# Value and recurrent-input projections regrouped into 512-column tiles, with the slab packing, weight prefetch and transposes adjusted to match

A Trainium2 kernel in Tile, reviewed for correctness before it was run.

## The reference

~~~python
import math
import jax, jax.numpy as jnp
from jax import lax
import numpy as np
D_MODEL = 1024
BATCH = 1
SEQ = 256
DEPTH = 2
N_HYB = (DEPTH + 1) // 2
N_REC = DEPTH // 2
NORM_EPS = 1e-6
CONV_K = 4
D_FF = 2816
D_SSM = D_MODEL
SSM_HEAD_DIM = 64
SSM_HEADS = D_SSM // SSM_HEAD_DIM
SSM_GROUPS = 2
SSM_STATE = 128
SSM_CONV_DIM = D_SSM + 2 * SSM_GROUPS * SSM_STATE
SSD_CHUNK = 128
FOX_HEAD_DIM = 128
FOX_HEADS = 8
D_FOX = FOX_HEADS * FOX_HEAD_DIM
Q_BLOCK = 128
HYB_IN = D_SSM + SSM_CONV_DIM + SSM_HEADS + 3 * D_FOX + FOX_HEADS
D_RNN = D_MODEL
RNN_BLOCKS = 8
RNN_BLOCK = D_RNN // RNN_BLOCKS
RG_LRU_C = 8.0
kernel_name = "hybrid_ssd_fox_rglru_macaron_sandwich"
def rms_norm(x, g):
    xf = x.astype(jnp.float32)
    y = xf * lax.rsqrt(jnp.mean(xf * xf, axis=-1, keepdims=True) + NORM_EPS)
    return (y * g.astype(jnp.float32)).astype(x.dtype)
def swiglu(x, w_in, w_out):
    gate, up = jnp.split(x @ w_in, 2, axis=-1)
    return (jax.nn.silu(gate) * up) @ w_out
def causal_conv(x, w, bias):
    s = x.shape[1]
    kw = w.shape[0]
    xp = jnp.pad(x, ((0, 0), (kw - 1, 0), (0, 0)))
    y = xp[:, 0:s] * w[0]
    for k in range(1, kw):
        y = y + xp[:, k:k + s] * w[k]
    return y + bias
def ssd_chunked(xh, dt, a, bm, cm):
    b, s, nh, p = xh.shape
    g, n = bm.shape[-2:]
    kh = nh // g
    c = s // SSD_CHUNK
    X = (xh.astype(jnp.float32) * dt[..., None]).reshape(b, c, SSD_CHUNK, g, kh, p)
    Bc = bm.astype(jnp.float32).reshape(b, c, SSD_CHUNK, g, n)
    Cc = cm.astype(jnp.float32).reshape(b, c, SSD_CHUNK, g, n)
    dA = (dt * a).reshape(b, c, SSD_CHUNK, g, kh).transpose(0, 3, 4, 1, 2)
    a_cs = jnp.cumsum(dA, axis=-1)
    causal = jnp.tril(jnp.ones((SSD_CHUNK, SSD_CHUNK), dtype=bool))
    seg = a_cs[..., :, None] - a_cs[..., None, :]
    L = jnp.exp(jnp.where(causal, seg, -jnp.inf))
    cb = jnp.einsum("bclgn,bcsgn->bgcls", Cc, Bc)
    y_diag = jnp.einsum("bgkcls,bcsgkp->bclgkp", L * cb[:, :, None], X)
    decay_states = jnp.exp(a_cs[..., -1:] - a_cs)
    states = jnp.einsum("bclgn,bgkcl,bclgkp->bcgkpn", Bc, decay_states, X)
    chunk_tot = a_cs[..., -1]
    chunk_cs = jnp.cumsum(chunk_tot, axis=-1)
    cs_prev = chunk_cs - chunk_tot
    seg_c = cs_prev[..., :, None] - chunk_cs[..., None, :]
    strict = jnp.tril(jnp.ones((c, c), dtype=bool), k=-1)
    decay_chunk = jnp.exp(jnp.where(strict, seg_c, -jnp.inf))
    init_states = jnp.einsum("bgkzc,bcgkpn->bzgkpn", decay_chunk, states)
    state_decay_out = jnp.exp(a_cs)
    y_off = jnp.einsum("bclgn,bcgkpn,bgkcl->bclgkp", Cc, init_states, state_decay_out)
    return (y_diag + y_off).reshape(b, s, nh, p)
def forgetting_attention(q, k, v, log_f):
    b, s, h, d = q.shape
    nblk = s // Q_BLOCK
    cum = jnp.cumsum(log_f, axis=1).transpose(0, 2, 1)
    qb = q.reshape(b, nblk, Q_BLOCK, h, d).transpose(1, 0, 2, 3, 4)
    cqb = cum.reshape(b, h, nblk, Q_BLOCK).transpose(2, 0, 1, 3)
    kpos = jnp.arange(s)
    scale = d ** -0.5
    def block(args):
        qi, ci, i = args
        logits = jnp.einsum("bqhd,bkhd->bhqk", qi, k).astype(jnp.float32) * scale
        logits = logits + ci[..., :, None] - cum[:, :, None, :]
        qpos = i * Q_BLOCK + jnp.arange(Q_BLOCK)
        mask = kpos[None, :] <= qpos[:, None]
        probs = jax.nn.softmax(jnp.where(mask, logits, -jnp.inf), axis=-1)
        return jnp.einsum("bhqk,bkhd->bqhd", probs.astype(v.dtype), v)
    out = lax.map(block, (qb, cqb, jnp.arange(nblk)))
    return out.transpose(1, 0, 2, 3, 4).reshape(b, s, h, d)
def hybrid_mixer(h, w_in, conv_w, conv_b, dt_bias, a_log, d_skip, ssm_norm_g, fox_b_f, w_out):
    b, s, _ = h.shape
    sizes = (D_SSM, SSM_CONV_DIM, SSM_HEADS, D_FOX, D_FOX, D_FOX)
    offs = np.cumsum(sizes).tolist()
    z, xbc, dt_raw, q, k, v, f_raw = jnp.split(h @ w_in, offs, axis=-1)
    xbc = jax.nn.silu(causal_conv(xbc, conv_w, conv_b))
    xs, bm, cm = jnp.split(xbc, [D_SSM, D_SSM + SSM_GROUPS * SSM_STATE], axis=-1)
    xh = xs.reshape(b, s, SSM_HEADS, SSM_HEAD_DIM)
    dt = jax.nn.softplus(dt_raw.astype(jnp.float32) + dt_bias.astype(jnp.float32))
    a = -jnp.exp(a_log.astype(jnp.float32))
    y = ssd_chunked(xh, dt, a,
                    bm.reshape(b, s, SSM_GROUPS, SSM_STATE),
                    cm.reshape(b, s, SSM_GROUPS, SSM_STATE))
    y = y + d_skip.astype(jnp.float32)[:, None] * xh.astype(jnp.float32)
    y = y.reshape(b, s, D_SSM) * jax.nn.silu(z.astype(jnp.float32))
    yg = y.reshape(b, s, SSM_GROUPS, D_SSM // SSM_GROUPS)
    yg = yg * lax.rsqrt(jnp.mean(yg * yg, axis=-1, keepdims=True) + NORM_EPS)
    y_ssm = (yg.reshape(b, s, D_SSM) * ssm_norm_g.astype(jnp.float32)).astype(h.dtype)
    log_f = jax.nn.log_sigmoid(f_raw.astype(jnp.float32) + fox_b_f.astype(jnp.float32))
    o = forgetting_attention(q.reshape(b, s, FOX_HEADS, FOX_HEAD_DIM),
                             k.reshape(b, s, FOX_HEADS, FOX_HEAD_DIM),
                             v.reshape(b, s, FOX_HEADS, FOX_HEAD_DIM), log_f)
    o = o.reshape(b, s, D_FOX).astype(h.dtype)
    return jnp.concatenate([y_ssm, o], axis=-1) @ w_out
def rg_lru(x, w_a, b_a, w_x, b_x, lam):
    b, s, d = x.shape
    xb = x.reshape(b, s, RNN_BLOCKS, RNN_BLOCK)
    r = jax.nn.sigmoid((jnp.einsum("bsnj,njk->bsnk", xb, w_a).reshape(b, s, d) + b_a).astype(jnp.float32))
    i = jax.nn.sigmoid((jnp.einsum("bsnj,njk->bsnk", xb, w_x).reshape(b, s, d) + b_x).astype(jnp.float32))
    log_a = RG_LRU_C * r * jax.nn.log_sigmoid(lam.astype(jnp.float32))
    a = jnp.exp(log_a)
    u = jnp.sqrt(-jnp.expm1(2.0 * log_a)) * (i * x.astype(jnp.float32))
    def combine(left, right):
        a1, b1 = left
        a2, b2 = right
        return a1 * a2, a2 * b1 + b2
    _, hs = lax.associative_scan(combine, (a, u), axis=1)
    return hs.astype(x.dtype)
def recurrent_mixer(h, w_in, conv_w, conv_b, w_a, b_a, w_x, b_x, lam, w_out):
    gate, xr = jnp.split(h @ w_in, 2, axis=-1)
    gate = jax.nn.gelu(gate, approximate=True)
    xr = causal_conv(xr, conv_w, conv_b)
    return (rg_lru(xr, w_a, b_a, w_x, b_x, lam) * gate) @ w_out
def setup_inputs(seed: int = 0) -> dict:
    key = jax.random.key(seed)
    ks = jax.random.split(key, 24)
    f32 = jnp.float32
    def nrm(k, shape, scale):
        return jax.random.normal(k, shape, f32) * scale
    def unif(k, shape, lo, hi):
        return jax.random.uniform(k, shape, f32, lo, hi)
    x = nrm(ks[0], (BATCH, SEQ, D_MODEL), 1.0)
    norm_g = 1.0 + nrm(ks[1], (DEPTH, 6, D_MODEL), 0.05)
    ffn_w_in = nrm(ks[2], (DEPTH, 2, D_MODEL, 2 * D_FF), D_MODEL ** -0.5)
    ffn_w_out = nrm(ks[3], (DEPTH, 2, D_FF, D_MODEL), D_FF ** -0.5)
    hyb_w_in = nrm(ks[4], (N_HYB, D_MODEL, HYB_IN), D_MODEL ** -0.5)
    ssm_conv_w = nrm(ks[5], (N_HYB, CONV_K, SSM_CONV_DIM), CONV_K ** -0.5)
    ssm_conv_b = nrm(ks[6], (N_HYB, SSM_CONV_DIM), 0.02)
    dt0 = jnp.exp(unif(ks[7], (N_HYB, SSM_HEADS), math.log(1e-3), math.log(1e-1)))
    ssm_dt_bias = dt0 + jnp.log(-jnp.expm1(-dt0))
    ssm_a_log = jnp.log(unif(ks[8], (N_HYB, SSM_HEADS), 1.0, 16.0))
    ssm_d = 1.0 + nrm(ks[9], (N_HYB, SSM_HEADS), 0.1)
    ssm_norm_g = 1.0 + nrm(ks[10], (N_HYB, D_SSM), 0.05)
    fox_b_f = unif(ks[11], (N_HYB, FOX_HEADS), 1.0, 4.0)
    hyb_w_out = nrm(ks[12], (N_HYB, D_SSM + D_FOX, D_MODEL), (D_SSM + D_FOX) ** -0.5)
    rec_w_in = nrm(ks[13], (N_REC, D_MODEL, 2 * D_RNN), D_MODEL ** -0.5)
    rec_conv_w = nrm(ks[14], (N_REC, CONV_K, D_RNN), CONV_K ** -0.5)
    rec_conv_b = nrm(ks[15], (N_REC, D_RNN), 0.02)
    rec_w_a = nrm(ks[16], (N_REC, RNN_BLOCKS, RNN_BLOCK, RNN_BLOCK), RNN_BLOCK ** -0.5)
    rec_b_a = nrm(ks[17], (N_REC, D_RNN), 0.02)
    rec_w_x = nrm(ks[18], (N_REC, RNN_BLOCKS, RNN_BLOCK, RNN_BLOCK), RNN_BLOCK ** -0.5)
    rec_b_x = nrm(ks[19], (N_REC, D_RNN), 0.02)
    a0 = unif(ks[20], (N_REC, D_RNN), 0.9, 0.999)
    s0 = a0 ** (1.0 / RG_LRU_C)
    rec_lambda = jnp.log(s0) - jnp.log1p(-s0)
    rec_w_out = nrm(ks[21], (N_REC, D_RNN, D_MODEL), D_RNN ** -0.5)
    return {"x": x, "norm_g": norm_g, "ffn_w_in": ffn_w_in, "ffn_w_out": ffn_w_out,
            "hyb_w_in": hyb_w_in, "ssm_conv_w": ssm_conv_w, "ssm_conv_b": ssm_conv_b,
            "ssm_dt_bias": ssm_dt_bias, "ssm_a_log": ssm_a_log, "ssm_d": ssm_d,
            "ssm_norm_g": ssm_norm_g, "fox_b_f": fox_b_f, "hyb_w_out": hyb_w_out,
            "rec_w_in": rec_w_in, "rec_conv_w": rec_conv_w, "rec_conv_b": rec_conv_b,
            "rec_w_a": rec_w_a, "rec_b_a": rec_b_a, "rec_w_x": rec_w_x, "rec_b_x": rec_b_x,
            "rec_lambda": rec_lambda, "rec_w_out": rec_w_out}
def reference(x, norm_g, ffn_w_in, ffn_w_out, hyb_w_in, ssm_conv_w, ssm_conv_b, ssm_dt_bias,
              ssm_a_log, ssm_d, ssm_norm_g, fox_b_f, hyb_w_out, rec_w_in, rec_conv_w, rec_conv_b,
              rec_w_a, rec_b_a, rec_w_x, rec_b_x, rec_lambda, rec_w_out):
    for layer in range(DEPTH):
        g = norm_g[layer]
        h = swiglu(rms_norm(x, g[0]), ffn_w_in[layer, 0], ffn_w_out[layer, 0])
        x = x + 0.5 * rms_norm(h, g[1])
        h = rms_norm(x, g[2])
        if layer % 2 == 0:
            i = layer // 2
            h = hybrid_mixer(h, hyb_w_in[i], ssm_conv_w[i], ssm_conv_b[i], ssm_dt_bias[i],
                             ssm_a_log[i], ssm_d[i], ssm_norm_g[i], fox_b_f[i], hyb_w_out[i])
        else:
            j = layer // 2
            h = recurrent_mixer(h, rec_w_in[j], rec_conv_w[j], rec_conv_b[j], rec_w_a[j], rec_b_a[j],
                                rec_w_x[j], rec_b_x[j], rec_lambda[j], rec_w_out[j])
        x = x + rms_norm(h, g[3])
        h = swiglu(rms_norm(x, g[4]), ffn_w_in[layer, 1], ffn_w_out[layer, 1])
        x = x + 0.5 * rms_norm(h, g[5])
    return x
_drawn_inputs = setup_inputs
def setup_inputs(seed=0):
    import zlib
    import numpy as np
    out = dict(_drawn_inputs(seed))
    spreads = {}
    factors = {'rec_b_a': 30.316, 'rec_b_x': 8.0}
    for name, (base, spread) in spreads.items():
        noise = np.random.default_rng([zlib.crc32(name.encode()), seed]).standard_normal(out[name].shape)
        drawn = base * np.exp(spread * noise) if base else spread * noise
        out[name] = __import__('jax').numpy.asarray(drawn.astype(out[name].dtype))
    for name, factor in factors.items():
        out[name] = (out[name] * factor).astype(out[name].dtype)
    return out
~~~

## The kernel before

This version passed the check below.

Parts that the change does not touch are left out, as marked.

~~~python
from contextlib import ExitStack
import concourse.bass as bass
import concourse.tile as tile
from concourse import mybir
from concourse.masks import make_identity
from concourse._compat import with_exitstack
F32 = mybir.dt.float32
F32R = mybir.dt.float32r
BF16 = mybir.dt.bfloat16
AF = mybir.ActivationFunctionType
ALU = mybir.AluOpType
AX = mybir.AxisListType
PSUM = bass.MemoryType.PSUM
P = 128
NT = 2
DM = 1024
KT = DM // P
DFF = 2816
NF = DFF // P
HEADS = 16
FOX = 8
EPS = 1e-6
NEG = -1e30
SLAB = 1024
NA = 3
BEHIND = 2
DEFER = 7
LATE = {"hyb": 5, "rec": 6}
URGENT = 200
WARM = 5
LOOKAHEAD = {"ffn": 7, "hyb": 6, "rec": 6}
LAG = {"norm": 6.0, "hid0": 8.2, "hid": 6.3, "dtf": 1.3, "gates": 16.5, "cb": 7.0, "ssd0": 5.3, "st": 3.9, "scan": 18.0,
       "gn1": 11.9, "gn2": 8.6, "qk": 2.2, "sm": 8.5, "pt": 2.3, "turn": 2.7, "rnn": 0.3, "conv0": 3.9, "conv1": 2.6}
def ffn_plan(ph):
    if ph:
        plan = [("A", ph, f, t) for t in range(NT) for f in range(NA)]
    else:
        plan = [("A", ph, f, t) for f in range(NA) for t in range(NT)]
    pend, late = list(range(NA)), []
    def out(f):
        plan.append(("O", ph, f, 0))
        if f < NF - DEFER:
            plan.append(("O", ph, f, 1))
        else:
            late.append(f)
    for f in range(NA, NF):
        plan.append(("B", ph, f))
        for _ in range(2 if len(pend) > BEHIND else 1):
            out(pend.pop(0))
        pend.append(f)
# ... lines 51 to 54 left out
    late.append(NF - 1)
    if ph < len(PHASES) - 1:
        return plan + [("O", ph, f, 1) for f in late] + [("END", ph, 1)]
    return plan + [("O", ph, f, 1, h) for h in range(2) for f in late] + [("END", ph, 1)]
def out_plan(ph, n, defer):
    plan = []
    for k in range(n):
        plan.append(("O", ph, k, 0))
        if k < n - defer:
            plan.append(("O", ph, k, 1))
    plan.append(("END", ph, 0))
    return plan + [("O", ph, k, 1) for k in range(n - defer, n)] + [("END", ph, 1)]
def hyb_plan(ph):
    plan = []
    for t in range(NT):
        plan += [("V", ph, c, t) for c in range(3)]
    plan += [("DTF", ph, 0)] + [("V", ph, 3, t) for t in range(NT)]
    plan += [("XBC", ph, c) for c in (8, 9, 10, 11, 0, 1, 2, 3, 4, 5, 6, 7)]
    plan += [("Z", ph, c) for c in range(8)]
    for h in range(FOX):
        plan += [("Q", ph, h), ("K", ph, h)]
    return plan + out_plan(ph, 16, DEFER - 1)
def rec_plan(ph):
    plan = [("RA", ph, c, t) for cs in ((0, 1, 2), (3,)) for t in range(NT) for c in cs]
    plan += [("GATE", ph, n) for n in range(8)]
    return plan + out_plan(ph, 8, DEFER - 1)
def slabs_of(op):
    kind, ph = op[0], op[1]
    if kind in ("A", "B", "V", "RA"):
        return [(kind if kind in ("V", "RA") else "I", ph, op[2], j) for j in range(2)]
    if kind in ("DTF", "XBC", "Z", "Q", "K", "GATE", "O"):
        return [(kind, ph, op[2])]
    return []
PHASES = (("ffn", 0, 0), ("hyb", 0), ("ffn", 0, 1), ("ffn", 1, 0), ("rec", 0), ("ffn", 1, 1))
@with_exitstack
def hybrid_trunk(ctx: ExitStack, tc: tile.TileContext, x_in, norm_g, ffn_in, ffn_out,
                 hyb_cols, hyb_v, hyb_dtf, conv_s, bias_dtf, a_log, d_rep, ssm_g, hyb_out,
                 rec_a, rec_cols, rec_vec, rec_wa, rec_wx, rec_out, out):
    nc = tc.nc
    pe, act, dve, pool, sp = nc.tensor, nc.scalar, nc.vector, nc.gpsimd, nc.sync
    const = ctx.enter_context(tc.tile_pool(name="const", bufs=1))
    res = ctx.enter_context(tc.tile_pool(name="res", bufs=1))
    rawp = ctx.enter_context(tc.tile_pool(name="rawp", bufs=1))
    wp = ctx.enter_context(tc.tile_pool(name="wp", bufs=1))
    work = ctx.enter_context(tc.tile_pool(name="work", bufs=1))
    psr = ctx.enter_context(tc.tile_pool(name="psr", bufs=4, space=PSUM))
    psa = ctx.enter_context(tc.tile_pool(name="psa", bufs=4, space=PSUM))
    ctx.enter_context(tc.manual_schedule(engines={mybir.EngineType.PE}))
    clock, later = [0.0], []
    def mm(ps, lhsT, rhs, start, stop):
        n = 1
        for size in rhs.shape[1:]:
            n *= size
        clock[0] += n * (1 if rhs.dtype == F32R and n >= 256 else 4) / 2400.0
        pe.matmul(ps, lhsT=lhsT, rhs=rhs, start=start, stop=stop)
    def flip(ps, src):
        clock[0] += 0.11
        pe.transpose(ps, src, ident)
    def step(item):
        try:
            item[0] = clock[0] + next(item[1])
        except StopIteration:
            later.remove(item)
    def spawn(gen):
        item = [clock[0], gen]
        later.append(item)
        step(item)
    def catch_up():
        while later:
            item = min(later, key=lambda i: i[0])
            if item[0] > clock[0]:
                break
            step(item)
    def until(done):
        while not done():
            item = min(later, key=lambda i: i[0])
            clock[0] = max(clock[0], item[0])
            step(item)
    def rot():
        return psr.tile([P, 512], F32, name="rot")
    def side():
        return psa.tile([P, 512], F32, name="side")
    start_pool = tc.tile_pool(name="start", bufs=1)
    begin = start_pool.__enter__()
    g_row = begin.tile([P, DM], F32, name="g_row")
    sp.dma_start(g_row[0:32, :], norm_g[0, 0:1, :].broadcast_to([32, DM]))
    xs = [res.tile([P, DM], F32, name=f"x{t}") for t in range(NT)]
    for t in range(NT):
        sp.dma_start(xs[t], x_in[t * P:(t + 1) * P, :])
    ones = const.tile([P, P], F32, name="ones")
    dve.memset(ones, 1.0)
    act.activation(begin.tile([P, 1], F32, name="table"), ones[:, 0:1], func=AF.Silu)
    first = begin.tile([P, P], F32, name="first")
# ... lines 148 to 151 left out
    ident = const.tile([P, P], F32, name="ident")
# ... lines 153 to 157 left out
    for plan in plans:
        for op in plan:
            for key in slabs_of(op):
                if key not in where:
                    where[key] = len(order)
                    order.append(key)
    def slab_src(key):
        kind, ph = key[0], key[1]
        what = PHASES[ph]
        if kind == "I":
            return ffn_in[what[1], what[2], key[2], key[3]]
        if kind == "O":
            if what[0] == "ffn":
                return ffn_out[what[1], what[2], key[2]]
            return (hyb_out if what[0] == "hyb" else rec_out)[key[2]]
        if kind == "V":
            return hyb_v[key[2], key[3]]
        if kind == "DTF":
            return hyb_dtf
        if kind == "RA":
            return rec_a[key[2], key[3]]
        if kind == "GATE":
            return rec_cols[key[2]]
        return hyb_cols[{"Z": 0, "XBC": 8, "Q": 20, "K": 28}[kind] + key[2]]
    def is_late(key):
        what = PHASES[key[1]][0]
        return key[0] == "O" and (what == "ffn" or key[2] >= {"hyb": 16, "rec": 8}[what] - LATE[what])
    split, ready, state = {}, [0], {}
    pools, held_pool = {}, []
    hold, norms, splits = [], set(), []
    def behind(ins, firsts):
        for h in firsts:
            if h.ins.engine == ins.ins.engine:
                tc.add_manual_dep(ins.ins, h.ins.name, mybir.DependencyInfo(
                    mybir.DependencyClass.NoSync, mybir.DependencyReason.DATA), reason="norms and splits in turn")
        return ins
    def prepare(n):
        while ready[0] < min(n, len(order)):
            key = order[ready[0]]
            late = is_late(key)
            if late and key[1] not in pools:
                break
            ready[0] += 1
            src = slab_src(key)
            width = src.shape[1]
            raw = rawp.tile([P, SLAB], F32, name="raw", bufs=4)
            state["load"] = [sp.dma_start(raw[:, 0:width], src)]
            slots = 8 if not late else 7 if PHASES[key[1]][0] == "ffn" else LATE[PHASES[key[1]][0]]
            w = (pools[key[1]] if late else wp).tile([P, 2, SLAB], F32R, name="w", bufs=slots)
            c = slice(0, width)
            splits[:] = [behind(act.copy(w[:, 0, c], raw[:, c]), hold)]
            splits.append(behind(dve.tensor_tensor(w[:, 1, c], raw[:, c], w[:, 0, c].bitcast(F32), op=ALU.subtract), hold))
            split[key] = w
    def slabs(op):
        keys = slabs_of(op)
        if keys:
            if is_late(keys[0]):
                until(lambda: op[1] in pools)
            prepare(max(where[k] for k in keys) + 1 + (0 if norms else LOOKAHEAD[PHASES[op[1]][0]]))
        return [split[k] for k in keys]
    def halves(dst, ps):
        tmp = work.tile([P, 256], F32, name="half", bufs=2)
        act.copy(tmp, ps[:, 256:512])
        dve.tensor_tensor(dst, ps[:, 0:256], tmp, op=ALU.add)
    def mm_wide(ps, steps):
        n = len(steps)
        for k, (sh, sl, mhl, mh) in enumerate(steps):
            wide = lambda: mm(ps, sh, mhl, k == 0, k == n - 1)
            if k < n - 1:
                wide()
            mm(ps[:, 0:256], sl, mh, False, False)
            if k == n - 1:
                wide()
            elif k == n // 2 - 1:
                catch_up()
    def split_to(hi, lo, src):
        return act.copy(hi, src), dve.tensor_tensor(lo, src, hi.bitcast(F32), op=ALU.subtract)
    power = const.tile([P, 1], F32, name="power")
    dve.memset(power, -0.5)
# ... lines 237 to 239 left out
    def g_tile(l, j, name):
        g = work.tile([P, DM], F32, name=name, bufs=1)
        behind(sp.dma_start(g, norm_g[l, j:j + 1, :].broadcast_to([P, DM])), state["load"])
        return g
    def mean_square(src_halves, weight, firsts=()):
        ms = work.tile([P, 2], F32, name="ms", bufs=4)
        for h, src in enumerate(src_halves):
            junk = work.tile([P, 512], BF16, name="junk", bufs=1)
# ... lines 248 to 250 left out
    def pre_norm(ph, t, xT, lag):
        xt = xs[t]
        xn = []
        with tc.high_priority(offset=400):
            ms = mean_square([xt[:, 0:512], xt[:, 512:1024]], 1.0)
            r = work.tile([P, 1], F32, name="r", bufs=4)
            rstd_of(r, ms, 1.0)
            for h in range(2):
                cols = slice(h * 512, (h + 1) * 512)
                xn.append(work.tile([P, 512], F32, name="xn", bufs=3))
                dve.scalar_tensor_tensor(xn[h], xt[:, cols], r, state["g_pre"][:, cols], op0=ALU.mult, op1=ALU.mult)
        norms.add((ph, t))
        yield lag
        for h in range(2):
            ps = rot()
            for k in range(4):
                flip(ps[:, k * P:(k + 1) * P], xn[h][:, k * P:(k + 1) * P])
            with tc.high_priority(offset=400):
                dst = [xT[:, 4 * h:4 * h + 4, j, t * P:(t + 1) * P] for j in range(2)]
                held = split_to(dst[0], dst[1], ps.rearrange("p (k c) -> p k c", k=4))
        hold[:] = held
        norms.discard((ph, t))
        normed.add((ph, t))
    def new_xT():
        return res.tile([P, KT, 2, NT * P], F32R, name="xT")
    def finish(ph, t, acc, weight):
        xt = xs[t]
        last = ph == len(PHASES) - 1
        upto = [where[k] for op in (plans[ph + 1][:2 * NA] if not last else []) for k in slabs_of(op)]
        prepare(max(upto, default=0) + 1)
        with tc.high_priority(offset=400):
            firsts = splits + hold
            ms = mean_square(acc, weight, firsts)
            r = work.tile([P, 1], F32, name="r", bufs=4)
            rstd_of(r, ms, weight)
            hg = []
            for h in range(2):
                cols = slice(h * 512, (h + 1) * 512)
                hg.append(work.tile([P, 512], F32, name="xn", bufs=3))
                behind(dve.tensor_tensor(hg[h], acc[h], state["g_post"][:, cols], op=ALU.mult), firsts)
            for h in range(2):
                cols = slice(h * 512, (h + 1) * 512)
                dve.scalar_tensor_tensor(
                    xt[:, cols], hg[h], r, xt[:, cols], op0=ALU.mult, op1=ALU.add)
                if last:
                    (sp, act)[h].dma_start(out[t * P:(t + 1) * P, cols], xt[:, cols])
        if not last:
            if t == 0:
                state["xT_next"] = new_xT()
            spawn(pre_norm(ph + 1, t, state["xT_next"], LAG["norm"]))
    gsrc = [(0, 0), (0, 2), (0, 4), (1, 0), (1, 2), (1, 4)]
    def first_norms(xT):
# ... lines 303 to 310 left out
        for _ in range(WARM):
            mm(warm[:, 0:P], ones, ones, True, True)
        gain, xg, dg, rs = [], [], [], []
        def scale(t):
            turn(dve.tensor_scalar(dg[t], ident, rs[t], None, op0=ALU.mult))
        for h in range(2):
            gain.append(rot())
            mm(gain[h], first, g_row[:, h * 512:(h + 1) * 512], True, True)
        for t in range(NT):
            ms = work.tile([P, 2], F32, name="ms", bufs=4)
            r = work.tile([P, 1], F32, name="r", bufs=4)
            rs.append(r)
            xg.append(begin.tile([P, 2, 512], F32, name="xg", bufs=2))
            dg.append(begin.tile([P, P], F32, name="dg", bufs=2))
            for h in range(2):
                src = xs[t][:, h * 512:(h + 1) * 512]
                junk = work.tile([P, 512], BF16, name="junk", bufs=1)
                turn(act.activation(junk, src, func=AF.Square, scale=1.0 / 32.0, accum_out=ms[:, h:h + 1]))
                if h:
                    for ins in rstd_of(r, ms, 1.0):
                        turn(ins)
                    if not t:
                        scale(t)
                turn(dve.tensor_tensor(xg[t][:, h, :], src, gain[h], op=ALU.mult))
        scale(1)
        hold[:] = latest.values()
        prepare(1)
        for ins in splits:
            turn(ins)
        for t in range(NT):
            for h in range(2):
                ps = side()
                for k in range(4):
                    c = slice(k * P, (k + 1) * P)
                    mm(ps[:, c], xg[t][:, h, c], dg[t], True, True)
                dst = [xT[:, 4 * h:4 * h + 4, j, t * P:(t + 1) * P] for j in range(2)]
                for ins in split_to(dst[0], dst[1], ps.rearrange("p (k c) -> p k c", k=4)):
                    turn(ins)
                if h and not t:
                    hold[:] = latest.values()
                    prepare(2)
                    for ins in splits:
                        turn(ins)
# ... lines 354 to 358 left out
    def out_step(accs, k, t, n, act_hl, w, halves=(0, 1)):
        if t not in accs:
            accs[t] = [side(), side()]
        acc, cols = accs[t], slice(t * P, (t + 1) * P)
        for h in halves:
            wc = slice(h * 512, (h + 1) * 512)
            i = 0
            for a, b in ((0, 0), (0, 1), (1, 0)):
                mm(acc[h], act_hl[a][:, cols], w[:, b, wc], k == 0 and i == 0, k == n - 1 and i == 2)
                i += 1
    def b_one(xT, w, m=P):
        ps = rot()
        n = 0
        for k in range(KT):
            c = slice(k * m, (k + 1) * m)
            for a, b in ((0, 0), (0, 1), (1, 0)):
                mm(ps[0:m, 0:256], w[:, a, c], xT[:, k, b, :], n == 0, n == 3 * KT - 1)
                n += 1
            if k == KT // 2 - 1:
                catch_up()
        return ps[0:m, 0:256]
    def a_one(xT, t, s):
        ps = rot()
        tt = slice(t * P, (t + 1) * P)
        n = 0
        for k in range(KT):
            c = slice((k % 4) * 256, (k % 4 + 1) * 256)
            for a, b in ((0, 0), (0, 1), (1, 0)):
                mm(ps[:, 0:256], xT[:, k, a, tt], s[k // 4][:, b, c], n == 0, n == 3 * KT - 1)
                n += 1
            if k == KT // 2 - 1:
                catch_up()
        return ps[:, 0:256]
    def b_tile(xT, s, off):
        ps = rot()
        steps = []
        for k in range(KT):
            c, w = slice((k % 4) * 256 + off, (k % 4) * 256 + off + P), s[k // 4]
            steps.append((w[:, 0, c], w[:, 1, c], xT[:, k, :, :], xT[:, k, 0, :]))
        mm_wide(ps, steps)
        return ps
    def a_tile(xT, t, s):
        ps = rot()
        tt = slice(t * P, (t + 1) * P)
        steps = []
        for k in range(KT):
            c = slice((k % 4) * 256, (k % 4 + 1) * 256)
            w = s[k // 4]
            steps.append((xT[:, k, 0, tt], xT[:, k, 1, tt], w[:, :, c], w[:, 0, c]))
        mm_wide(ps, steps)
        return ps
    def run_ffn(ph, plan, xT, weight, hid):
        n_hid = DEFER + BEHIND + 1
        hidden, accs, made, turning = {}, {}, set(), []
        def hidden_tile(f):
            if f not in hidden:
                hidden[f] = [hid.tile([P, NT * P], F32R, name="hid", bufs=2 * n_hid) for _ in range(2)]
            return hidden[f]
        def hidden_of(f, t, ps):
            with tc.high_priority(offset=URGENT):
                sg = hid.tile([P, 256], F32, name="sg", bufs=2)
                halves(sg, ps)
                h32 = hid.tile([P, 256], F32, name="h32", bufs=2)
                act.activation(h32[:, 0:P], sg[:, 0:P], func=AF.Silu)
                dve.tensor_tensor(h32[:, P:256], h32[:, 0:P], sg[:, P:256], op=ALU.mult)
            yield LAG["hid" if ph else "hid0"]
            pt = rot()
            flip(pt[:, 0:P], h32[:, P:256])
            ht = hidden_tile(f)
            cols = slice(t * P, (t + 1) * P)
            with tc.high_priority(offset=URGENT):
                split_to(ht[0][:, cols], ht[1][:, cols], pt[:, 0:P])
            made.add((f, t))
            turning.pop()
        for op in plan:
# ... lines 434 to 436 left out
            if kind == "A":
# ... lines 438 to 441 left out
                turning.append(f)
                spawn(hidden_of(f, t, ps))
            elif kind == "B":
                f = op[2]
                pg, pu = b_tile(xT, s, 0), b_tile(xT, s, P)
                sg = hid.tile([P, 256], F32, name="sg", bufs=2)
                up = hid.tile([P, 256], F32, name="up", bufs=2)
# ... lines 449 to 461 left out
    def softplus(dst, u, n, pool_):
        e, z, s = (pool_.tile([P, n], F32, name=f"sp{j}") for j in range(3))
# ... lines 464 to 485 left out
    def run_hyb(ph, plan, xT, mp):
        y = mp.tile([P, 8, 256], F32, name="y")
        o = mp.tile([P, 8, 256], F32, name="o")
        dsk = mp.tile([P, 8], F32, name="dsk")
        act.dma_start(dsk, d_rep)
        gs = mp.tile([P, 8], F32, name="gs")
        act.dma_start(gs, ssm_g)
        cs = mp.tile([P, 64], F32, name="cs")
        dt = mp.tile([P, NT, 24], F32, name="dt")
        dec = mp.tile([P, HEADS], F32, name="dec")
        rows = tc.dram_tile([24, 256], F32, name="rows")
        at_pool = tc.tile_pool(name="at", bufs=1)
        at = at_pool.__enter__()
        upper = at.tile([P, P], F32, name="upper")
        mask3 = at.tile([P, 3 * P], F32, name="mask3")
# ... lines 501 to 506 left out
        v = [at.tile([P, DM], F32, name=f"v{t}") for t in range(NT)]
        sd_pool = tc.tile_pool(name="sd", bufs=1)
        sd = sd_pool.__enter__()
        xc = sd.tile([P, 8, 256], F32, name="xc")
        bc = sd.tile([P, 4, 256], F32, name="bc")
        cw = sd.tile([P, 12, 5], F32, name="cw")
        act.dma_start(cw, conv_s)
        dve.tensor_scalar(cw, cw, 0.5, None, op0=ALU.mult)
        bias = sd.tile([P, 24], F32, name="bias")
        act.dma_start(bias, bias_dtf.broadcast_to([P, 24]))
        am = sd.tile([P, HEADS], F32, name="am")
        act.dma_start(am, a_log.broadcast_to([P, HEADS]))
        act.activation(am, am, func=AF.Exp)
        u = sd.tile([P, NT, 24], F32, name="u")
        d = sd.tile([P, NT, 24], F32, name="d")
        d0f = sd.tile([P, 24], F32, name="d0f")
        csT = sd.tile([24, 256], F32, name="csT")
        cbm = sd.tile([P, 4, P], F32, name="cbm")
        btok = sd.tile([P, 2, P], F32, name="btok")
# ... lines 526 to 528 left out
        def gates(praw):
            ut = sd.tile([24, 256], F32, name="ut")
# ... lines 531 to 575 left out
        def ssd(g):
# ... lines 577 to 580 left out
            X = []
            for t in range(NT):
# ... lines 583 to 585 left out
                X.append(sd.tile([P, 8, 64], F32, name=f"X{t}"))
                dve.tensor_tensor(X[t], px.rearrange("p (h c) -> p h c", h=8), over(dt[:, t, hs], 64), op=ALU.mult)
            dX = sd.tile([P, 8, 64], F32, name="dX")
# ... lines 589 to 592 left out
            st = sd.tile([P, 8, 64], F32, name="dX")
            act.copy(st, pst.rearrange("p (h c) -> p h c", h=8))
            for q in range(2):
                h0 = 8 * g + 4 * q
                ca = sd.tile([P, 4, 256], F32, name="ca")
                act.dma_start(ca, rows[h0:h0 + 4, :].rearrange("h t -> (h t)").unsqueeze(0).broadcast_to([P, 4 * 256]))
                gm = []
                for t in range(NT):
                    m = sd.tile([P, 4, P], F32, name="gm", bufs=2)
# ... lines 602 to 611 left out
                for jj in range(2):
# ... lines 613 to 621 left out
                    sk = at.tile([P, 256], F32, name="src", bufs=2)
# ... lines 623 to 625 left out
            tot = at.tile([P, 256], F32, name="src", bufs=2)
            for j in range(4):
                sq = tot if j == 0 else at.tile([P, 256], F32, name="th", bufs=2)
# ... lines 629 to 635 left out
            rr = at.tile([P, NT], F32, name="rr", bufs=2)
# ... lines 637 to 639 left out
            for t in range(NT):
                dg.append(at.tile([P, P], F32, name="dg", bufs=2))
# ... lines 642 to 646 left out
            for j in range(4):
                c = 4 * g + j
                dve.scalar_tensor_tensor(y[:, c, :], y[:, c, :], gs[:, c:c + 1], pr[:, 0:256], op0=ALU.mult, op1=ALU.mult)
                done.add(("out", c))
            done.add(("ssd", g))
            if {("ssd", 0), ("ssd", 1)} <= done:
                sd_pool.__exit__(None, None, None)
        def fox(h):
            qT, kT = qk.pop(("Q", h)), qk.pop(("K", h))
            cumf = at.tile([P, 256], F32, name="cumf", bufs=2)
            act.dma_start(cumf, rows[HEADS + h:HEADS + h + 1, :].broadcast_to([P, 256]))
            m = at.tile([P, 3 * P], F32, name="m", bufs=2)
            c0, c1 = HEADS + h, 24 + HEADS + h
            dve.scalar_tensor_tensor(m[:, 0:P], mask3[:, 0:P], cs[:, c0:c0 + 1], cumf[:, 0:P], op0=ALU.add, op1=ALU.subtract)
            dve.scalar_tensor_tensor(m[:, P:3 * P], mask3[:, P:3 * P], cs[:, c1:c1 + 1], cumf, op0=ALU.add, op1=ALU.subtract)
            yield LAG["qk"]
            ps = temp()
            mm(ps[:, 0:P], qT[:, 0:P], kT[:, 0:P], True, True)
            mm(ps[:, P:3 * P], qT[:, P:256], kT, True, True)
            dve.scalar_tensor_tensor(m, ps[:, 0:3 * P], 128.0 ** -0.5, m, op0=ALU.mult, op1=ALU.add)
            mx, sm = at.tile([P, 2], F32, name="mx", bufs=2), at.tile([P, 2], F32, name="sm", bufs=2)
            spans = (slice(0, P), slice(P, 3 * P))
            for t, c in enumerate(spans):
                dve.tensor_reduce(mx[:, t:t + 1], m[:, c], axis=AX.X, op=ALU.max, negate=True)
                act.activation(m[:, c], m[:, c], func=AF.Exp, bias=mx[:, t:t + 1], accum_out=sm[:, t:t + 1])
            dve.reciprocal(sm, sm)
            for t, c in enumerate(spans):
                dve.tensor_scalar(m[:, c], m[:, c], sm[:, t:t + 1], None, op0=ALU.mult)
            yield LAG["sm"]
            pt = temp()
            for j in range(3):
                flip(pt[:, j * P:(j + 1) * P], m[:, j * P:(j + 1) * P])
            pT = at.tile([P, 3 * P], F32, name="pT", bufs=2)
            act.copy(pT, pt[:, 0:3 * P])
            yield LAG["pt"]
            hc = slice(h * P, (h + 1) * P)
            po = temp()
            mm(po[:, 0:P], v[0][:, hc], pT[:, 0:P], True, True)
            mm(po[:, P:256], v[0][:, hc], pT[:, P:2 * P], True, False)
            mm(po[:, P:256], v[1][:, hc], pT[:, 2 * P:3 * P], False, True)
            act.copy(o[:, h, :], po[:, 0:256])
            done.add(("out", 8 + h))
            if h == FOX - 1:
                while not {("ssd", 0), ("ssd", 1)} <= done:
                    yield 0.5
                at_pool.__exit__(None, None, None)
                held_pool.append(tc.tile_pool(name=f"late{ph}", bufs=1))
                pools[ph] = held_pool[0].__enter__()
        for op in plan:
            kind = op[0]
            s = slabs(op)
            catch_up()
            if kind == "V":
                c, t = op[2], op[3]
                until(lambda: (ph, t) in normed)
                act.copy(v[t][:, c * 256:(c + 1) * 256], a_one(xT, t, s))
            elif kind == "DTF":
                spawn(gates(b_one(xT, s[0], 24)))
            elif kind == "XBC":
                c = op[2]
                src = b_one(xT, s[0])
                h = at.tile([P, 256], F32, name="hc", bufs=2)
                th = at.tile([P, 256], F32, name="th", bufs=2)
                conv(src, cw[:, c, :], h)
                act.activation(th, h, func=AF.Tanh)
                dve.scalar_tensor_tensor(xc[:, c, :] if c < 8 else bc[:, c - 8, :], th, 1.0, h, op0=ALU.add, op1=ALU.mult)
                if c == 11:
                    spawn(weights_cb())
                elif c in (3, 7):
                    spawn(ssd(c // 4))
            elif kind == "Z":
                c = op[2]
                zp = b_one(xT, s[0])
                th = at.tile([P, 256], F32, name="th", bufs=2)
                act.activation(th, zp, func=AF.Tanh, scale=0.5)
                dve.scalar_tensor_tensor(y[:, c, :], th, 1.0, zp, op0=ALU.add, op1=ALU.mult)
                done.add(("z", c))
            elif kind in ("Q", "K"):
                until(lambda: op[2] < 2 or ("out", 6 + op[2]) in done)
                qk[(kind, op[2])] = at.tile([P, 256], F32, name="qk", bufs=4)
                act.copy(qk[(kind, op[2])], b_one(xT, s[0]))
                if kind == "K":
                    spawn(fox(op[2]))
            elif kind == "O":
                k, t = op[2], op[3]
                until(lambda: ("out", k) in done)
                if k not in parts:
                    keep = k >= 16 - DEFER + 1
                    until(lambda: not keep or ph in pools)
                    parts[k] = [(pools[ph] if keep else mp).tile([P, 256], F32R, name="os", bufs=2 * DEFER if keep else 4)
                                for _ in range(2)]
                    split_to(parts[k][0], parts[k][1], y[:, k, :] if k < 8 else o[:, k - 8, :])
                out_step(accs, k, t, 16, parts[k], s[0])
            else:
                finish(ph, op[2], accs[op[2]], 1.0)
    def run_rec(ph, plan, xT, mp):
        gt = mp.tile([P, 8, 256], F32, name="gt")
        lr_pool = tc.tile_pool(name="lr", bufs=1)
        lr = lr_pool.__enter__()
        rv = lr.tile([P, 8, 8], F32, name="rv")
        act.dma_start(rv, rec_vec)
        wa, wx = lr.tile([P, 8, P], F32, name="wa"), lr.tile([P, 8, P], F32, name="wx")
        act.dma_start(wa, rec_wa)
        act.dma_start(wx, rec_wx)
        hb = lr.tile([P, 8, 2], F32, name="hb")
        dve.tensor_scalar(hb, rv[:, :, 5:7], 0.5, None, op0=ALU.mult)
        lm, ls = lr.tile([P, 8], F32, name="lm"), lr.tile([P, 8], F32, name="ls")
        dve.tensor_scalar(lm, rv[:, :, 7], -1.0, None, op0=ALU.mult)
        softplus(ls, lm, 8, lr)
        dve.tensor_scalar(ls, ls, -4.0, None, op0=ALU.mult)
        xr = lr.tile([P, 8, 256], F32, name="xr")
        accs, parts, done, turning, squared, rooted = {}, {}, set(), [], {}, {}
        def turn(c, t, ps):
            xa = lr.tile([P, 256], F32, name="xa", bufs=2)
            act.copy(xa, ps)
            yield LAG["turn"]
            pt = rot()
            for j in range(2):
                flip(pt[:, j * P:(j + 1) * P], xa[:, j * P:(j + 1) * P])
            act.copy(xr[:, 2 * c:2 * c + 2, t * P:(t + 1) * P], pt[:, 0:256].rearrange("p (j c) -> p j c", j=2))
            done.add(("x", c, t))
            turning.pop()
            if {("x", c, 0), ("x", c, 1)} <= done and c % 2:
                spawn(lru(2 * c - 2))
        def lru(n0):
            nn = slice(n0, n0 + 4)
            c = lr.tile([P, 4, 256], F32, name="c", bufs=2)
            for j in range(4):
                conv(xr[:, n0 + j, :], rv[:, n0 + j, :], c[:, j, :])
            yield LAG["conv1" if n0 else "conv0"]
            r, i, a = (mp.tile([P, 4, 256], F32, name=f"sc{j}", bufs=2) for j in range(3))
            for j in range(4):
                n = n0 + j
                yield LAG["rnn"]
                pr, pi = (rot(), rot()) if accs else (side(), side())
                mm(pr[:, 0:256], wa[:, n, :], c[:, j, :], True, True)
                mm(pi[:, 0:256], wx[:, n, :], c[:, j, :], True, True)
                act.activation(r[:, j, :], pr[:, 0:256], func=AF.Tanh, scale=0.5, bias=hb[:, n, 0:1])
                act.activation(i[:, j, :], pi[:, 0:256], func=AF.Tanh, scale=0.5, bias=hb[:, n, 1:2])
# ... lines 786 to 791 left out
            if n0 == 4:
                lr_pool.__exit__(None, None, None)
                held_pool.append(tc.tile_pool(name=f"late{ph}", bufs=1))
                pools[ph] = held_pool[0].__enter__()
            while 4 not in squared:
                yield 0.5
            rooted[n0] = behind(act.activation(r, r, func=AF.Sqrt, scale=0.25), [squared[4]])
            dve.tensor_tensor(r, r, i, op=ALU.mult)
            for j in range(4):
                dve.tensor_tensor_scan(i[:, j, :], a[:, j, :], r[:, j, :], 0.0, op0=ALU.mult, op1=ALU.add)
            while ("gate", n0 + 3) not in done or 4 not in rooted:
                yield 0.5
            behind(act.activation(gt[:, nn, :], gt[:, nn, :], func=AF.Gelu_apprx_tanh), [rooted[4]])
            dve.tensor_tensor(gt[:, nn, :], gt[:, nn, :], i, op=ALU.mult)
            two = wp.tile([P, 2, 4, 256], F32R, name="w", bufs=8)
            split_to(two[:, 0, :, :], two[:, 1, :, :], gt[:, nn, :])
            parts.update((n0 + j, [two[:, k, j, :] for k in range(2)]) for j in range(4))
            done.update(("out", n) for n in range(n0, n0 + 4))
        for op in plan:
            kind = op[0]
            s = slabs(op)
            catch_up()
            if kind == "RA":
                c, t = op[2], op[3]
                until(lambda: (ph, t) in normed)
                ps = a_one(xT, t, s)
                until(lambda: len(turning) < 2)
                turning.append(c)
                spawn(turn(c, t, ps))
            elif kind == "GATE":
                n = op[2]
                act.copy(gt[:, n, :], b_one(xT, s[0]))
                done.add(("gate", n))
            elif kind == "O":
                k, t = op[2], op[3]
                until(lambda: ("out", k) in done)
                out_step(accs, k, t, 8, parts[k], s[0])
            else:
                finish(ph, op[2], accs[op[2]], 1.0)
    def run(ph, xT):
        what = PHASES[ph]
        l, j = gsrc[ph]
        def gains():
            if not ph:
                yield 10.0
            state["g_post"] = g_tile(l, j + 1, "g_post")
            if ph + 1 < len(PHASES):
                state["g_pre"] = g_tile(gsrc[ph + 1][0], gsrc[ph + 1][1], "g_pre")
            yield 0.0
        spawn(gains())
        with ExitStack() as mine:
            mp = mine.enter_context(tc.tile_pool(name=f"ph{ph}", bufs=1))
            if what[0] == "ffn":
                pools[ph] = mp
                run_ffn(ph, plans[ph], xT, 0.5, mp)
            else:
                (run_hyb if what[0] == "hyb" else run_rec)(ph, plans[ph], xT, mp)
                held_pool.pop().__exit__(None, None, None)
        return state.get("xT_next")
    for ph in range(len(PHASES)):
        xT = run(ph, xT)
_OUT = (256, 1024)
def _arrays(inp):
    import numpy as np
    a = {k: np.asarray(v) for k, v in inp.items()}
    c = np.ascontiguousarray
    L = a["ffn_w_in"].shape[0]
    w = a["ffn_w_in"].reshape(L, 2, 2, 4, P, 2, NF, P)
    ffn_in = c(w.transpose(0, 1, 6, 2, 4, 3, 5, 7)).reshape(L, 2, NF, 2, P, SLAB)
    ffn_out = a["ffn_w_out"].reshape(L, 2, NF, P, DM)
    hw = a["hyb_w_in"][0]
    def cols(m):
        n = m.shape[1] // P
        return c(m.reshape(KT, P, n, P).transpose(2, 1, 0, 3)).reshape(n, P, SLAB)
    def wide(m):
        n = m.shape[1] // 256
        return c(m.reshape(2, 4, P, n, 256).transpose(3, 0, 2, 1, 4)).reshape(n, 2, P, SLAB)
    z, xbc, dt, q, k, v, f = np.split(hw, np.cumsum([1024, 1536, 16, 1024, 1024, 1024]), axis=1)
    dtf = np.concatenate([dt, f], axis=1).reshape(KT, P, 24).transpose(1, 0, 2).reshape(P, KT * 24)
    rw = a["rec_w_in"][0]
    chan = lambda m, n: m.reshape(-1, n, P).transpose(2, 1, 0)
    return {
        "x": a["x"].reshape(256, DM),
        "norm_g": a["norm_g"],
        "ffn_in": ffn_in,
        "ffn_out": ffn_out,
        "hyb_cols": np.concatenate([cols(z), cols(xbc), cols(q), cols(k)]),
        "hyb_v": wide(v),
        "hyb_dtf": dtf,
# ... lines 881 to 884 left out
        "ssm_g": chan(a["ssm_norm_g"], 8)[:, :, 0],
        "hyb_out": a["hyb_w_out"][0].reshape(16, P, DM),
        "rec_a": wide(rw[:, 1024:]),
        "rec_cols": cols(rw[:, :1024]),
# ... lines 889 to 891 left out
        "rec_wx": a["rec_w_x"][0].transpose(1, 0, 2),
        "rec_out": a["rec_w_out"][0].reshape(8, P, DM),
    }
def kernel(**inputs):
# ... lines 896 to 900 left out
    for name, a in _arrays(inputs).items():
        a = np.ascontiguousarray(a)
        arrays[f"in_{name}_dram"] = a
        args.append(nc.dram_tensor(f"in_{name}_dram", a.shape, mybir.dt.from_np(a.dtype), kind="ExternalInput").ap())
    args.append(nc.dram_tensor("out_0_dram", _OUT, F32, kind="ExternalOutput").ap())
    with tile.TileContext(nc) as tc:
        hybrid_trunk(tc, *args)
    r = run_bass_kernel_spmd(nc, [arrays], core_ids=[0])
    return r.results[0]["out_0_dram"].reshape(1, 256, 1024)
~~~

## The change

The token-major projections of the hybrid and recurrent mixers (`V` and `RA`) now produce 512 output columns per accumulation group instead of 256, filling a whole PSUM bank and halving the number of stationary loads. The host packs each weight slab as two contraction blocks by 512 columns, so one output tile takes four slabs and the two tiles together fill the eight `w` slots. Prefetch is capped until a tile's slabs have been used for both token halves, and `finish` stages all eight slabs ahead of the next mixer. The recurrent path then transposes four blocks at a time and starts one `lru` group per tile.

~~~diff
--- before.py
+++ after.py
@@ -65,24 +65,24 @@
     plan.append(("END", ph, 0))
     return plan + [("O", ph, k, 1) for k in range(n - defer, n)] + [("END", ph, 1)]
 def hyb_plan(ph):
     plan = []
-    for t in range(NT):
-        plan += [("V", ph, c, t) for c in range(3)]
-    plan += [("DTF", ph, 0)] + [("V", ph, 3, t) for t in range(NT)]
+    plan += [("V", ph, 0, 0), ("V", ph, 1, 0), ("V", ph, 0, 1), ("DTF", ph, 0), ("V", ph, 1, 1)]
     plan += [("XBC", ph, c) for c in (8, 9, 10, 11, 0, 1, 2, 3, 4, 5, 6, 7)]
     plan += [("Z", ph, c) for c in range(8)]
     for h in range(FOX):
         plan += [("Q", ph, h), ("K", ph, h)]
     return plan + out_plan(ph, 16, DEFER - 1)
 def rec_plan(ph):
-    plan = [("RA", ph, c, t) for cs in ((0, 1, 2), (3,)) for t in range(NT) for c in cs]
+    plan = [("RA", ph, c, t) for t in range(NT) for c in range(2)]
     plan += [("GATE", ph, n) for n in range(8)]
     return plan + out_plan(ph, 8, DEFER - 1)
 def slabs_of(op):
     kind, ph = op[0], op[1]
-    if kind in ("A", "B", "V", "RA"):
-        return [(kind if kind in ("V", "RA") else "I", ph, op[2], j) for j in range(2)]
+    if kind in ("A", "B"):
+        return [("I", ph, op[2], j) for j in range(2)]
+    if kind in ("V", "RA"):
+        return [(kind, ph, op[2], j) for j in range(4)]
     if kind in ("DTF", "XBC", "Z", "Q", "K", "GATE", "O"):
         return [(kind, ph, op[2])]
     return []
 PHASES = (("ffn", 0, 0), ("hyb", 0), ("ffn", 0, 1), ("ffn", 1, 0), ("rec", 0), ("ffn", 1, 1))
@@ -212,9 +212,14 @@
         keys = slabs_of(op)
         if keys:
             if is_late(keys[0]):
                 until(lambda: op[1] in pools)
-            prepare(max(where[k] for k in keys) + 1 + (0 if norms else LOOKAHEAD[PHASES[op[1]][0]]))
+            n = max(where[k] for k in keys) + 1 + (0 if norms else LOOKAHEAD[PHASES[op[1]][0]])
+            if op[0] in ("V", "RA", "DTF"):
+                n = min(n, where[(plans[op[1]][0][0], op[1], 0, 0)] + 8 + 4 * state.get(("spent", op[1]), 0))
+            if op[0] in ("V", "RA") and op[3]:
+                state["spent", op[1]] = op[2] + 1
+            prepare(n)
         return [split[k] for k in keys]
     def halves(dst, ps):
         tmp = work.tile([P, 256], F32, name="half", bufs=2)
         act.copy(tmp, ps[:, 256:512])
@@ -275,9 +280,9 @@
         return res.tile([P, KT, 2, NT * P], F32R, name="xT")
     def finish(ph, t, acc, weight):
         xt = xs[t]
         last = ph == len(PHASES) - 1
-        upto = [where[k] for op in (plans[ph + 1][:2 * NA] if not last else []) for k in slabs_of(op)]
+        upto = [where[k] for op in (plans[ph + 1][:2 * NA if PHASES[ph + 1][0] == "ffn" else 3] if not last else []) for k in slabs_of(op)]
         prepare(max(upto, default=0) + 1)
         with tc.high_priority(offset=400):
             firsts = splits + hold
             ms = mean_square(acc, weight, firsts)
@@ -381,15 +386,15 @@
         ps = rot()
         tt = slice(t * P, (t + 1) * P)
         n = 0
         for k in range(KT):
-            c = slice((k % 4) * 256, (k % 4 + 1) * 256)
+            c = slice((k % 2) * 512, (k % 2 + 1) * 512)
             for a, b in ((0, 0), (0, 1), (1, 0)):
-                mm(ps[:, 0:256], xT[:, k, a, tt], s[k // 4][:, b, c], n == 0, n == 3 * KT - 1)
+                mm(ps, xT[:, k, a, tt], s[k // 2][:, b, c], n == 0, n == 3 * KT - 1)
                 n += 1
-            if k == KT // 2 - 1:
+            if k % 2 and k < KT - 1:
                 catch_up()
-        return ps[:, 0:256]
+        return ps
     def b_tile(xT, s, off):
         ps = rot()
         steps = []
         for k in range(KT):
@@ -698,9 +703,9 @@
             catch_up()
             if kind == "V":
                 c, t = op[2], op[3]
                 until(lambda: (ph, t) in normed)
-                act.copy(v[t][:, c * 256:(c + 1) * 256], a_one(xT, t, s))
+                act.copy(v[t][:, c * 512:(c + 1) * 512], a_one(xT, t, s))
             elif kind == "DTF":
                 spawn(gates(b_one(xT, s[0], 24)))
             elif kind == "XBC":
                 c = op[2]
@@ -756,19 +761,19 @@
         dve.tensor_scalar(ls, ls, -4.0, None, op0=ALU.mult)
         xr = lr.tile([P, 8, 256], F32, name="xr")
         accs, parts, done, turning, squared, rooted = {}, {}, set(), [], {}, {}
         def turn(c, t, ps):
-            xa = lr.tile([P, 256], F32, name="xa", bufs=2)
+            xa = lr.tile([P, 512], F32, name="xa", bufs=2)
             act.copy(xa, ps)
             yield LAG["turn"]
             pt = rot()
-            for j in range(2):
+            for j in range(4):
                 flip(pt[:, j * P:(j + 1) * P], xa[:, j * P:(j + 1) * P])
-            act.copy(xr[:, 2 * c:2 * c + 2, t * P:(t + 1) * P], pt[:, 0:256].rearrange("p (j c) -> p j c", j=2))
+            act.copy(xr[:, 4 * c:4 * c + 4, t * P:(t + 1) * P], pt.rearrange("p (j c) -> p j c", j=4))
             done.add(("x", c, t))
             turning.pop()
-            if {("x", c, 0), ("x", c, 1)} <= done and c % 2:
-                spawn(lru(2 * c - 2))
+            if {("x", c, 0), ("x", c, 1)} <= done:
+                spawn(lru(4 * c))
         def lru(n0):
             nn = slice(n0, n0 + 4)
             c = lr.tile([P, 4, 256], F32, name="c", bufs=2)
             for j in range(4):
@@ -863,10 +868,10 @@
     def cols(m):
         n = m.shape[1] // P
         return c(m.reshape(KT, P, n, P).transpose(2, 1, 0, 3)).reshape(n, P, SLAB)
     def wide(m):
-        n = m.shape[1] // 256
-        return c(m.reshape(2, 4, P, n, 256).transpose(3, 0, 2, 1, 4)).reshape(n, 2, P, SLAB)
+        n = m.shape[1] // 512
+        return c(m.reshape(4, 2, P, n, 512).transpose(3, 0, 2, 1, 4)).reshape(n, 4, P, SLAB)
     z, xbc, dt, q, k, v, f = np.split(hw, np.cumsum([1024, 1536, 16, 1024, 1024, 1024]), axis=1)
     dtf = np.concatenate([dt, f], axis=1).reshape(KT, P, 24).transpose(1, 0, 2).reshape(P, KT * 24)
     rw = a["rec_w_in"][0]
     chan = lambda m, n: m.reshape(-1, n, P).transpose(2, 1, 0)
~~~

## The check

The check is the build for the chip, then a run in the instruction-level simulator with its race detector on. The run must end, and the outputs must be finite and agree with the reference within bounds. The ways it can end:

A. it passes
B. a data race: two accesses to the same memory (SBUF, PSUM or DRAM) that nothing orders, a PSUM bank conflict among them
C. a semaphore race: a wait that different increments can meet, or an increment or clear that is not ordered with a wait and can change what the wait sees
D. deadlock or hang: instructions wait on each other for ever, whether the build finds the cycle, the simulator stops, or the run times out
E. NaN or inf turns up in an output or on the way
F. wrong values: finite, but they differ from the reference by more than the check allows
G. a read of memory that was never written or still holds another tile's data, or an access out of bounds
H. the build refuses the kernel: no space, an operand or instruction that the hardware rules do not allow, or a check of the builder such as low-precision accumulation
I. the chip stops the program with an error

## The review, before the run

**Slots of `w` (greatest risk: deadlock).** `wp` has 8 slots and each `V` or `RA` tile needs 4 slabs for both token halves, so both tiles occupy all 8.
- With base the index of the first `V` slab, `V(0,0)`, `V(1,0)` and `V(0,1)` are capped at base+8. That is exactly what `V(1,*)` needs (largest index base+7, plus 1).
- `V(0,1)` sets `spent` to 1 after its own cap is computed. `DTF` asks for min(base+15, base+12), prepares indices 8 to 11 and needs only 9. These take the slots of tile 0, whose last reader is already in the PE order.
- `V(1,1)` adds nothing. `XBC` 8 is uncapped and asks for base+16, after the last reads of tile 1.
- For `RA`, `RA(1,1)` reaches base+12 (GATE 0 to 3) after `RA(0,1)` has been emitted. GATE 0 comes after `RA(1,1)`.
- No required slab waits on a matmul placed behind it.

**`finish` prefetch.** `[:3]` covers both tiles, so 8 slabs are prepared, and `mean_square` is placed behind the eighth split. The previous holders are the last ffn `I` slabs, whose `B` matmuls precede the final `O` of t=0. There is no cycle. The conditional does not index `PHASES[ph + 1]` in the last phase.

**`two` tiles in tag `w`.** These are two tiles, plus at most six ph5 slabs while they live, which makes 8 as before. When the first is emitted around GATE 4, GATE 4 to 7 with O0 and O1 make 6 others.

**Layout.** `m.reshape(4, 2, P, n, 512).transpose(3, 0, 2, 1, 4)` puts row (2j+kk)·128+p in slab j, partition p, column kk·512. The kernel reads `s[k // 2]` with offset `(k % 2) * 512`. 1024 columns give n=2, which matches c in 0..1 and j in 0..3 in `slabs_of` and `slab_src`.

**PSUM.** 512 fp32 is one bank, the limit the Trainium skill's PSUM page gives for one matmul output. The group has 24 matmuls, with start at 0 and stop at 23. `catch_up` at k=1, 3, 5 writes other tiles. In the busiest `RA(1,0)` the interleaved work takes about three `rot` tiles (two from `pre_norm`, one from `turn`), plus the group's own, out of 4.

**`turn`.** `xa` has two buffers, and `until(lambda: len(turning) < 2)` leaves at most one earlier tile alive. Four flips fill `pt`. Channel block 4c+j goes to `xr[:, 4 * c:4 * c + 4, ...]`. `lru(4*c)` starts only when both halves of its four blocks are in `done`, once per c.

**Lifetime of `lr` (least trusted).** `lru(4)` closes the pool that `lru(0)` also uses, and their starts are now closer.
- With Ta the end of `RA(0,1)`, `turn(0,1)` runs at about Ta+3.8, so `lru(0)` resumes at about Ta+8.2.
- `turn(1,1)` is due at Ta+8.3, and both are picked up in the middle of GATE 1, at Ta+9.4.
- `lru(4)` resumes no earlier than about Ta+12.4. By then `lru(0)` has run its j loop, because each j advances the clock 0.85 against a yield of 0.3. All its reads of `wa`, `wx` and `c` are emitted before the exit.

**`gates` against `ssd`.** After `DTF` comes one 512-wide group of 5.12 µs, where there used to be two of 2.56 µs. The `catch_up` points fall at the same 1.28 µs spacing, so the emission order against the `XBC` ops is unchanged. `DTF` reads both token halves and follows the `until` of `V(0,1)` for t=1.

**Space.** Only `xa` grows, by 2 KiB, in `lr`. The visible tiles of `lr` come to about 28.5 KiB, and the 48 KiB late pool replaces it on top of the same pools.

**Numerics.** The three products per k and their order are the same, and no dtype changes.

Chances: A 0.89, B 0.01, C 0.01, D 0.04, E 0.005, F 0.02, G 0.01, H 0.01, I 0.005.
Forecast: A.

## The result

The version passed the check. It also gave the right result on a Trainium2 chip.

## Which parts matter

Each of these was run through the same check:

- the change without its part at lines 69 to 71 (from `for t in range(NT):`) of the kernel before: was refused by the build ("IndexError: index 2 for dimension 0 is out of range [0, 2) for [2, 4, 128, 1024]. Note bass does not support negative indexing. /   line 468, in run_ffn: finish(ph, op[2], accs[op[2]], weight) /   line 287, in finish: prepare(max(upto, default=0) + 1)")
- the change without its part at lines 78 to 84 (from `plan = [("RA", ph, c, t) for cs in ((0, 1, 2), (3,)) for t in range(NT`) of the kernel before: was refused by the build ("IndexError: list index out of range /   line 855, in hybrid_trunk: xT = run(ph, xT) /   line 851, in run: (run_hyb if what[0] == "hyb" else run_rec)(ph, plans[ph], xT, mp)")
- the change without its part at lines 702 to 760 (from `act.copy(v[t][:, c * 256:(c + 1) * 256], a_one(xT, t, s))`) of the kernel before: was refused by the build ("AssertionError: tensor_copy free size mismatch: AP[0] has 256 elements per partition, AP[1] has 512 elements per partition /   line 912, in kernel: hybrid_trunk(tc, *args) /   line 857, in hybrid_trunk: xT = run(ph, xT)")

## Why

The version passed, and it also gave the right result on a Trainium2 chip. The points below are readings of the code, except where a run is named.

**The eight `w` slots.** Call the index of the first `V` slab base.
- Each 512-column tile takes four slabs, so the two tiles fill all eight slots. Tile 0's slots come free only after `V(0,1)`, and tile 1's after `V(1,1)`.
- In `slabs`, the limit `8 + 4 * state.get(("spent", op[1]), 0)` holds `V(0,0)`, `V(1,0)` and `V(0,1)` to base+8.
- `V(0,1)` sets the count to 1 after its own limit is computed. `DTF` may therefore go to base+12, which refills tile 0's four slots.
- `XBC` 8 asks for base+16 after `V(1,1)` has been emitted, which refills tile 1's slots.
- In the recurrent plan, `RA(1,1)` reaches base+12 and GATE 0 reaches base+15, again behind the reads whose slots they take.

Whether the kernel would fail without this limit is not shown. The extra splits might only wait for a slot.

**The prefetch in `finish`.** This place is narrow, because the gain multiply into `hg` is put `behind` the newest splits.
- With `else 3`, the slice covers `V(0,0)`, `V(1,0)` and `V(0,1)`, which is exactly eight slabs.
- A slice of `2 * NA` = 6 ops would include `DTF` and `XBC` 8 and ask for base+10.
- In code order, `finish` for t=0 comes first and `V(0,1)` later. The split of base+8 would wait for a slot that `V(0,1)` still has to read.
- `V(0,1)` would wait for the normed activations. Those wait for `hg`, which stands behind the DVE split of base+9. That is a cycle (not run).

**Plan, packing and tile width.** These must agree, and three runs show it.
- With the old `hyb_plan`, the build stopped in `finish` on "index 2 for dimension 0 is out of range [0, 2) for [2, 4, 128, 1024]". The three-op slice then reaches a tile c=2 that the new packing does not have.
- With the old `rec_plan` and `slabs_of`, it stopped on "list index out of range". This fits two slabs per tile against `s[k // 2]`, which needs four.
- With the old copy into `v` and the old width of `xa`, it stopped on "256 elements per partition" against "512 elements per partition".

**Values.** Row (2j+kk)·128+p lands in slab j, partition p, column kk·512, which is what `s[k // 2]` and `(k % 2) * 512` read. The order of k and of the three products is unchanged. Keeping the old offset `(k % 4) * 256` at the 512-column width would pair wrong weights at k % 4 of 1 and 2 without any shape error there, and would run past the 1024-column slab at k % 4 of 3 (not run).

**PSUM.** A 512-column fp32 output fills one bank, the limit the Trainium skill's PSUM page gives for one matmul. One group owns the whole `rot` tile, and `start` is set only at n=0. Interleaved work writes other tiles.

**`turn`.** Four flips write all 512 columns of `pt`, and the copy reads all of them. Keeping `range(2)` with the wide copy would read two blocks that were not transposed (not run).

**Closing `lr`.** `lru(4)` closes the pool that `lru(0)` reads.
- It does so only after its own four trips of the j loop.
- `step` reads `clock[0]` before it calls `next`, so a trip that costs 0.85 µs with a yield of 0.3 is due again at once.
- By the review's clock, `lru(4)` resumes no earlier than about Ta+12.4. The last trip of `lru(0)` is due near Ta+11.9, so it goes first.

This order comes from the clock model; no explicit wait enforces it.

**Not settled.** No run removes the prefetch limit, the slice in `finish` or the packing alone. The lines left out, parts of `lru` and `gates` among them, cannot be checked here, and no timing is shown.

## On a chip

A simulator pass by itself leaves open the behaviour of real engine timing. Here the stated result answers that for the values of the run on the chip, since the version was right on a Trainium2 chip. Speed on the chip is not shown.

## The review in hindsight

The forecast was right, and the deciding step was the slot count: the limits base+8 and base+12 set against the place of `V(0,1)` and `V(1,1)` in the plan, with the finding that "No required slab waits on a matmul placed behind it." It also checked the packing index by index, which the runs with a part left out confirm as the coupled area: all three failed at build on an index or a size.

It singled out the lifetime of `lr` as the least trusted place and worked it out with clock values. The result holds, but the argument omits its strongest fact: the exit in `lru(4)` stands after that generator's own four-trip loop, so the margin is wider than the resume time at Ta+12.4 suggests. It also states "each j advances the clock 0.85 against a yield of 0.3" without saying that this depends on `step` reading the clock before calling `next`.

On `finish` it verified that eight slabs fit. It did not say how close the edge was: in the hybrid plan the next op, `DTF`, if included in the slice, would have asked for a ninth slab.

## What to carry to other kernels

When a tile is widened, check the host packing, the plan's indices, the slab list and every consumer together: in the runs here, leaving any one of three such parts at its old form stopped the build on an index or a size. Then recount how many slots the wider working set holds and compare each prefetch limit with the position of the last reader in the issue order. For the accumulator, check that the wider output still fits the one PSUM bank that the Trainium skill's PSUM page allows a matmul.
